# A change to a kernel

A Trainium2 kernel in raw Bass. Each change is traced through the code before it is run; then its result is given, and at the end why.

## The inputs

From the reference program:

~~~python
D_MODEL = 1024
BATCH = 1
SEQ = 512
DEPTH = 2
N_MIXERS = 2
N_HGRN_LAYERS = (DEPTH + 1) // 2
N_DSA_LAYERS = DEPTH // 2
HGRN_EXPAND = 128
HGRN_HEADS = D_MODEL // HGRN_EXPAND
HGRN_DK = HGRN_EXPAND
HGRN_DV = D_MODEL // HGRN_HEADS
HGRN_CHUNK = 32
ATT_HEADS = 16
ATT_HEAD_DIM = D_MODEL // ATT_HEADS
ATT_KV_HEADS = 2
ATT_GROUP = ATT_HEADS // ATT_KV_HEADS
IDX_HEADS = 8
IDX_HEAD_DIM = 64
TOPK_MAX = 256
Q_BLOCK = 128
DSA_SPLITS = (ATT_HEADS * ATT_HEAD_DIM, ATT_KV_HEADS * ATT_HEAD_DIM, ATT_KV_HEADS * ATT_HEAD_DIM,
              IDX_HEADS * IDX_HEAD_DIM, IDX_HEAD_DIM, IDX_HEADS)
DSA_IN_WIDTH = sum(DSA_SPLITS)
REL_BUCKETS = 32
REL_MAX_DIST = 128
D_FF = 2816
CONV_WIDTH = 3
EPS = 1e-6
NEG_BIG = -1e30
TINY = 1e-30
N_MIXERS_2 = 3
GRID_W = 64
N_HEADS = 16
HEAD_DIM = D_MODEL // N_HEADS
N_KV_HEADS = 4
ROPE_THETA = 10000.0
HY_ORDER = 2
HY_EMB_DIM = 33
HY_FILTER_WIDTH = 64
HY_FAST_DECAY = 0.3
HY_SLOW_DECAY = 1.5
HY_TARGET = 1e-2
S5_GROUP = 16
def setup_inputs(seed=0):
    out = dict(first_inputs(seed))
    for name, value in second_inputs(seed + 1).items():
        if name != "x":
            out[name + "_2"] = value
    return out
def setup_inputs(seed=0):
    import zlib
    import numpy as np
    out = dict(_drawn_inputs(seed))
    spreads = {}
    factors = {'rel_bias': 4.501,
     'ffn_conv_b': 3.834,
     'norm1_g_2': 4.652,
     'norm2_g_2': 6.547,
     'final_g_2': 2.957,
     'attn_q_gain_2': 8.0,
     'attn_k_gain_2': 8.0,
     'hy_conv_b_2': 4.749,
     'hy_f_b1_2': 4.105,
     'hy_f_b2_2': 3.017,
     'hy_f_freq_2': 8.0,
     'ffn_conv_b_2': 8.0}
    for name, (base, spread) in spreads.items():
        noise = np.random.default_rng([zlib.crc32(name.encode()), seed]).standard_normal(out[name].shape)
        drawn = base * np.exp(spread * noise) if base else spread * noise
        out[name] = __import__('jax').numpy.asarray(drawn.astype(out[name].dtype))
    for name, factor in factors.items():
        out[name] = (out[name] * factor).astype(out[name].dtype)
    return out
~~~

## The kernel

This version passes the check below. Parts that the changes do not touch are left out, as marked.

~~~python
import math
from contextlib import ExitStack
import numpy as np
import concourse.bass as bass
from concourse import mybir
F = mybir.dt.float32
R = mybir.dt.float32r
ALU = mybir.AluOpType
ACTF = mybir.ActivationFunctionType
AX_X = mybir.AxisListType.X
MUL, ADD, SUB = ALU.mult, ALU.add, ALU.subtract
L = 512
D = 1024
NT = D // 128
# ... lines 15 to 17 left out
EPS = 1e-6
# ... lines 19 to 24 left out
GROUPS = ((0, 4), (4, 8), (8, 11))
ACT_RING = 10
NE, NADA = 4, 7
STAT, OTHER, OB, HB = 7, 3, 3, 7
# ... lines 29 to 46 left out
ADA = {0: (0, 0, 6), 1: (0, 6, 6), 2: (1, 0, 12)}
# ... lines 48 to 55 left out
    at = 0
# ... lines 57 to 66 left out
def shape_constants():
# ... lines 68 to 89 left out
    c["sin"] = np.sin(ang).astype(f32)[:, pair].T
    perm = np.zeros((128, 128), f32)
    i = np.arange(0, 128, 2)
# ... lines 93 to 100 stand in the diff
    fr = np.linspace(1e-4, 15, 16, dtype=f32)
    a2 = (w[:, None] * fr[None, :]).astype(f32)
    z = np.concatenate([tl[:, None], np.cos(a2), -np.sin(a2)], axis=1).astype(f32)
# ... lines 104 to 117 left out
    def then_inc(self, sem, by):
        return self
# ... lines 120 to 124 left out
    def wait_ge(self, sem, value):
        if self.e is not None and self.seen.get(sem, 0) < value:
            self.seen[sem] = value
            self.e.wait_ge(sem, value)
    @property
    def matmul(self):
        return self.e.matmul if self.e else nothing
# ... lines 132 to 135 left out
    def activation(self):
        return self.e.activation if self.e else nothing
# ... lines 138 to 144 left out
    def tensor_tensor(self):
        return self.e.tensor_tensor if self.e else nothing
# ... lines 147 to 150 left out
    def scalar_tensor_tensor(self):
        return self.e.scalar_tensor_tensor if self.e else nothing
# ... lines 153 to 159 left out
    def reciprocal(self):
        return self.e.reciprocal if self.e else nothing
# ... lines 162 to 171 left out
    def memset(self):
        return self.e.memset if self.e else nothing
# ... lines 174 to 180 left out
    def mark(self, name, *events, by=1):
        self.total[name] = self.total.get(name, 0) + by
        for event in events:
            self.value[event] = (name, self.total[name])
        self.newest[name.split("_")[0]] = (name, self.total[name])
        return (self.handles[name] if self.handles else None), by
    def end(self, engine, stage):
        self.value["end", stage, engine] = self.newest[engine]
    def at(self, *event):
        if self.counted is None:
            return None, 0
        name, value = self.counted[event]
        return self.handles[name], value
# ... lines 194 to 199 left out
        placed, at = [], 0
# ... lines 201 to 203 left out
        items.append(dict(key=key, parts=placed, kt=parts[0].shape[1], n=at, i=len(items)))
# ... lines 205 to 264 left out
def build(nc, A, out):
    ctx = ExitStack()
    with ctx:
        names = [0]
        def sb(shape, dt=F, stack=ctx):
            names[0] += 1
            return stack.enter_context(nc.sbuf_tensor(f"sb{names[0]}", list(shape), dt))
        ps = [ctx.enter_context(nc.psum_tensor(f"ps{b}", [128, 512], F)) for b in range(8)]
# ... lines 273 to 278 left out
        ident, ones = sb([128, 128]), sb([128, 128])
        quad = sb([128, 4, L])
        sq, ht = ([quad[:, 2 * i + n, :] for n in range(2)] for i in range(2))
        rb = [sb([128, L]) for _ in range(2)]
        eps, warm = sb([128, 1]), sb([128, 1])
# ... lines 284 to 287 left out
        g1c = sb([128, 8])
# ... lines 289 to 326 left out
        with ExitStack() as st:
            T = Memory()
            T.q = sb([128, 8, L], stack=st)
# ... lines 330 to 336 stand in the diff
            T.PT = [sb([128, 4, L], stack=st), quad]
            T.mx, T.nm, T.sm, T.rs = (sb([128, 8], stack=st) for _ in range(4))
# ... lines 339 to 350 left out
        def v(name, i=0, n=1):
            a, m = VEC[name]
            assert i + n <= m
            return vec[:, a + i:a + i + n]
# ... lines 355 to 373 left out
        def conv_weights(n):
            if n in (0, 1):
                wt = lambda tap, tile: v("cw0", 132 * n + 44 * tap + tile)
                bias = lambda tile: v("cb0", 44 * n + tile)
# ... lines 378 to 394 left out
        mark, at = signals.mark, signals.at
        def pe_program(pe):
            mark, at, end = signals.mark, signals.at, signals.end
            freed = [None] * 8
# ... lines 399 to 414 left out
            def project(sem, key, banks, done, then, tile=None, ready=None, rows=None, cols=(0, 1)):
# ... lines 416 to 423 left out
                for k in rows:
                    for event in ready(k):
                        pe.wait_ge(*at(*event))
                    for j in cols:
                        bk = banks[j]
                        c = slice(128 * j, 128 * j + 128)
                        last = k == it["kt"] - 1
                        m = product(ps[bk][:, :], [((a[:, k, c], b[:, k, c]), tile(k))], k == 0, last)
                        if last:
                            m.then_inc(*mark(sem, done[j], *([("used", key)] if j == 1 else [])))
                            freed[bk] = then[j]
            def project_tokens(key, c0, n, o, tt, ready):
                a, b = w_views(items[key])
                wait_weights(key)
                c = slice(128 * tt, 128 * tt + 128)
                for k in range(NT):
                    for event in ready(k):
# ... lines 441 to 449 stand in the diff
                    for i in ((0, 1) if gain else (0,)):
# ... lines 451 to 457 stand in the diff
                    then = [[("x", r, 2 * n + i)] for i in range(2)]
                    if stats and n == 3:
                        project(sem, keys[n], banks[n % 2], names, then, tile=tile, ready=ready, cols=(0,))
                        squared(4)
                        squared(5)
                        project(sem, keys[n], banks[n % 2], names, then, tile=tile, ready=ready, cols=(1,))
                    else:
                        project(sem, keys[n], banks[n % 2], names, then, tile=tile, ready=ready)
# ... lines 466 to 471 left out
            def begin():
                pe.wait_ge(*at("onehot"))
                pe.wait_ge(*at("rel_bias"))
                for i in range(2):
                    pe.matmul(ps[5 + i][0:16, 0:320], relb[:, :], oh[:, 320 * i:320 * i + 320], start=True, stop=True).then_inc(
                        *mark("pe_begin", ("bias_mm", i)))
                    freed[5 + i] = [("bias", i)]
                pe.wait_ge(*at("ones"))
                pe.wait_ge(*at("ident"))
# ... lines 481 to 487 stand in the diff
                    b = j % 4
# ... lines 489 to 494 left out
            def hgrn():
# ... lines 496 to 515 left out
                def head(h, rows):
# ... lines 517 to 540 left out
                def values(h):
# ... lines 542 to 558 left out
                    m.then_inc(*mark("pe_hgrn", ("o_mm", h)))
                    freed[OB] = [("o", h)]
# ... lines 561 to 567 stand in the diff
                for h in range(8):
                    for i, n in enumerate(ORDER):
                        if h < 7 and i < NT:
                            head(h + 1, (i,))
                        scores(h, n, LEVEL_BANKS[n_level % 4])
# ... lines 573 to 580 stand in the diff
            def ffn(n):
                stage, sem = f"ffn{n}", "pe_ffn"
                ready = lambda k: [("h", stage, k, "hi"), ("h", stage, k, "lo")]
                done, turns = [0], [0]
                r0 = {0: 2, 1: 6, 2: 11, 3: 15}[n]
                def ada_finish(upto):
                    for b in range(done[0], upto):
                        wait_bank(6)
                        pe.wait_ge(*at("ada", n, 8 * b + 7))
                        for i in range(4):
                            c = 4 * b + i
                            m = pe.matmul(ps[6][:, c:c + 1], acc[b % 2][:, 128 * i:128 * i + 128], ones[:, 0:1], start=True, stop=True,
                                          skip_group_check=True)
# ... lines 594 to 600 left out
                def down(gi):
                    q0, q1 = GROUPS[gi]
                    t0 = 2 * q0
                    last = gi == len(GROUPS) - 1
                    residual(sem, r0 + gi, [(stage, "down", gi, j) for j in range(4)], ((0, 1), (4, 5)),
                             lambda k: [("a", n, t0 + k, "hi"), ("a", n, t0 + k, "lo")],
                             tile=lambda k: (N.ah[:, (t0 + k) % ACT_RING, :], N.al[:, (t0 + k) % ACT_RING, :]),
                             stats=last, gain=n == 1)
# ... lines 609 to 624 left out
            def attend(stage, logits, value, M):
                units = UNITS[stage]
                n, sem = len(units), f"pe_{stage}"
                def turn(u):
                    keys = units[u][2]
                    for e in range(2):
                        b = TBANK[e]
                        pe.wait_ge(*at("scaled", stage, u, e))
                        wait_bank(b)
                        for s in range(keys // 128):
                            c = slice(128 * s, 128 * s + 128)
                            m = pe.transpose(ps[b][:, c], M.P[2 * (u % 4) + e][:, c], ident[:, :])
                        m.then_inc(*mark(sem, ("turned", stage, u, e)))
                        freed[b] = [("pt", stage, u, e)]
# ... lines 639 to 664 left out
            def dsa():
# ... lines 666 to 725 left out
                residual("pe_dsa", 5, [("dsa", "out", j) for j in range(4)], ((2, 3), (4, 5)),
# ... lines 727 to 753 stand in the diff
                    turn([2 * g, 2 * g + 1])
                for tt in range(4):
                    b = tt % 2
                    wait_bank(b)
                    project_tokens(("attn", "v"), 0, 256, ps[b][:, 0:256], tt, ready).then_inc(
                        *mark("pe_attn", ("av_mm", tt), *([("used", ("attn", "v"))] if tt == 3 else [])))
                    freed[b] = [("av", tt)]
                for c in range(4):
# ... lines 762 to 767 stand in the diff
                    pe.wait_ge(*at("rot", 4 + j))
                    pe.wait_ge(*at("rot", 3))
# ... lines 770 to 781 left out
            def hyena():
# ... lines 783 to 845 left out
                def invert(i):
                    wait_weights(("hy", "iv"))
                    for ft in range(2):
                        pe.wait_ge(*at("y", i, ft, "hi"))
                        pe.wait_ge(*at("y", i, ft, "lo"))
                        for ct in range(2):
# ... lines 852 to 854 left out
                            for half, (qc, qs) in enumerate(((0, 3), (2, 1))):
                                pairs = [((Y.yh[:, ft, q, cs], Y.yl[:, ft, q, cs]),
                                          (ivh[:, ft, 256 * g:256 * g + 256], ivl[:, ft, 256 * g:256 * g + 256]))
                                         for q, g in ((qc, half), (qs, 2 + half))]
                                m = product(ps[b][:, 256 * half:256 * half + 256], pairs, ft == 0 and half == 0, ft == 1,
                                            skip_group_check=True)
# ... lines 861 to 892 left out
                residual("pe_hy", 14, [("hy", "out", j) for j in range(4)], ((2, 3), (4, 5)),
# ... lines 894 to 899 stand in the diff
                        wait_bank(b)
                        for i in range(4):
                            j = 4 * half + i
                            pe.wait_ge(*at("x", 18, j))
                            m = pe.transpose(ps[b][:, 128 * i:128 * i + 128], x[:, j, 128 * tt:128 * tt + 128], ident[:, :])
                        m.then_inc(*mark("pe_end", ("out_turned", tt, half)))
# ... lines 906 to 926 stand in the diff
            mark, at, end = signals.mark, signals.at, signals.end
            def fence(stage):
                for eng in ("pe", "act", "dve", "pool"):
                    act.wait_ge(*at("end", stage, eng))
            def split(number):
# ... lines 932 to 939 left out
                    act.wait_ge(*at("used", by_number[it["before"]]["key"]))
# ... lines 941 to 951 stand in the diff
                    if shift is None:
                        act.wait_ge(*at("t", stage, j))
                        m = act.activation(hh[:, j, :], t[:, :], ACTF.Copy)
                    else:
                        act.wait_ge(*at("t", stage, j))
                        m = act.activation(hh[:, j, :], t[:, :], ACTF.Identity, bias=mod[:, shift + j:shift + j + 1])
# ... lines 958 to 969 stand in the diff
                    dst = (ht if i else sq)[j % 2]
                    if j >= 2:
                        act.wait_ge(*at("sq_used", r, i, j - 2))
                    act.activation(dst[:, :], x[:, j, :], ACTF.Square, scale=g).then_inc(*mark("act_sq", ("sq", r, i, j)))
# ... lines 974 to 980 left out
            def begin():
                act.dma_start(oh[:, :], A["c_onehot"]).then_inc(*mark("ld_onehot", ("onehot",), by=16))
                act.dma_start(relb[:, :], A["rel_bias"]).then_inc(*mark("ld_relb", ("rel_bias",), by=16))
                act.dma_start(vec[:, :], A["vec"]).then_inc(*mark("ld_vec", ("vec",), by=16))
# ... lines 985 to 991 stand in the diff
                        act.wait_ge(*at("sq0_used", j - 2))
                    act.activation(sq[j % 2][:, :], x[:, j, :], ACTF.Square).then_inc(*mark("act_begin", ("sq0", j)))
                    if j == 3:
                        split(0)
            def hgrn():
                fence("begin")
                act.wait_ge(*at("lb", 0))
                act.activation(lbt[:, 1, :], lbt[:, 0, :], ACTF.Exp).then_inc(*mark("act_hgrn", ("lb", 1)))
# ... lines 1000 to 1011 left out
                def head_inputs(h):
# ... lines 1013 to 1019 left out
                    act.activation(H.K[i][:, :], ps[0][:, :], ACTF.Sigmoid, scale=-1.0).then_inc(*mark("act_hgrn", ("k_raw", h)))
                    act.wait_ge(*at("q_mm", h))
                    act.copy(H.Q[i][:, :], ps[1][:, :]).then_inc(*mark("act_hgrn", ("q", h)))
                    act.wait_ge(*at("lb", 5))
# ... lines 1024 to 1030 stand in the diff
                        act.wait_ge(*at("far_used", h - 1))
                    dst, src = (H.SO[:, 0:512], slice(0, 512)) if n == 8 else (H.SO[:, 512:768], slice(0, 256))
# ... lines 1033 to 1035 left out
                for h in range(8):
# ... lines 1037 to 1045 left out
                    if h >= 2:
                        act.wait_ge(*at("o2_sum", h - 2))
                    act.activation(sq[i][:, :], ps[OB][:, :], ACTF.Square).then_inc(*mark("act_hgrn", ("o2", h)))
                    if h >= 2:
                        act.wait_ge(*at("m_o", h - 2))
                    else:
                        act.wait_ge(*at("h", "hgrn", 6 + h, "lo"))
                    act.activation(ht[i][:, :], ps[OB][:, :], ACTF.Copy, scale=v("gate_norm")).then_inc(*mark("act_hgrn", ("o", h)))
# ... lines 1054 to 1059 stand in the diff
                residual(1, [("hgrn", "out", j) for j in range(4)])
                end("act", "hgrn")
            def ada_load(n, slot):
                if n not in ADA:
                    return
                layer, b0, blocks = ADA[n]
                steps = 8 * blocks // ADA_SLOTS
                first = 0 if slot == 0 else min(steps * (slot - 1) + NADA, 8 * blocks)
# ... lines 1068 to 1073 left out
            def ffn(n, before):
# ... lines 1075 to 1080 left out
                def conv(cv, tile, b, dst, name):
                    wt, bias = cv
# ... lines 1083 to 1140 left out
            def dsa(before):
# ... lines 1142 to 1179 left out
                for c in range(4):
                    for i in range(2):
                        j, b = 2 * c + i, ((0, 1) if c % 2 else (2, 3))[i]
                        act.wait_ge(*at("dq_mm", j))
                        act.activation(S.q[:, j, :], ps[b][:, :], ACTF.Copy, scale=0.125).then_inc(*mark("act_dsa", ("dq", j)))
                    ahead(("dsa", "q", c))
                def soften(u, e):
# ... lines 1187 to 1191 left out
                    act.activation(P, P, ACTF.Exp, bias=S.nm[:, c:c + 1], scale=1.0, accum_out=S.sm[:, c:c + 1]).then_inc(
                        *mark("act_dsa", ("exp", "dsa", u, e)))
                attend("dsa", S, soften)
# ... lines 1195 to 1210 stand in the diff
                waiting = []
                def rotate(n, b, gain):
# ... lines 1213 to 1216 left out
                    act.activation(T.qg[i][:, :], ps[b][:, :], ACTF.Copy, scale=gain).then_inc(*mark("act_attn", ("rot_g", n)))
                    if n >= 2:
                        act.wait_ge(*at("rot_sum", n - 2))
# ... lines 1220 to 1226 stand in the diff
                for g in range(2):
                    turn([2 * g, 2 * g + 1], (0, 1) if g else (2, 3), v("k_gain"))
                    ahead(("attn", "kk", g))
                for tt in range(4):
                    act.wait_ge(*at("av_mm", tt))
                    act.copy(T.V[:, tt, :], ps[tt % 2][:, 0:256]).then_inc(*mark("act_attn", ("av", tt)))
# ... lines 1233 to 1245 left out
            def hyena(before):
# ... lines 1247 to 1334 left out
                    act.activation(hh[:, j, :], Y.u[:, j, :], ACTF.Copy).then_inc(*mark("act_h", ("h", "hy_o", j, "hi")))
# ... lines 1336 to 1366 stand in the diff
            mark, at, end = signals.mark, signals.at, signals.end
            def fence(stage):
                for eng in ("pe", "act", "dve", "pool"):
                    dve.wait_ge(*at("end", stage, eng))
            def step(*name):
                return mark("dve_step", name)
            def split_low(number):
                if number >= len(by_number):
                    return
                it = by_number[number]
                n, w = it["kt"] * it["n"], it["w"]
                dve.wait_ge(*at("hi", it["key"]))
                dve.tensor_tensor(wl[w][:, 0:n], raw[it["r"]][:, 0:n], wh[w][:, 0:n].bitcast(F), SUB).then_inc(*mark("dve_lo", ("lo", it["key"])))
            def ahead(key):
                after = items[key]["i"] + NW
                if after < len(by_number) and not by_number[after]["special"]:
                    split_low(after)
# ... lines 1384 to 1391 stand in the diff
                    if j >= 2:
                        dve.wait_ge(*at("h", stage, j - 2, "hi"))
                        dve.wait_ge(*at("h", stage, j - 2, "lo"))
                    dve.scalar_tensor_tensor(t[:, :], x[:, j, :], gain(j), ps[STAT][:, :], MUL, MUL).then_inc(*mark("dve_h", ("t", stage, j)))
                    dve.wait_ge(*at("h", stage, j, "hi"))
                    high = hh[:, j, :].bitcast(F)
                    if shift is None:
                        m = dve.tensor_tensor(hl[:, j, :], t[:, :], high, SUB)
                    else:
                        m = dve.scalar_tensor_tensor(hl[:, j, :], t[:, :], mod[:, shift + j:shift + j + 1], high, ADD, SUB)
                    m.then_inc(*mark("dve_h", ("h", stage, j, "lo")))
                    if j == 1 and within:
# ... lines 1404 to 1417 stand in the diff
                        j, b = 2 * n + i, banks[n % 2][i]
# ... lines 1419 to 1424 left out
                        m.then_inc(*mark("dve_x", ("x", r, j)))
# ... lines 1426 to 1434 left out
                    dve.tensor_copy(x[:, j, :], ps[j % 4][:, :]).then_inc(*mark("dve_x", ("x", 0, j)))
                split_low(0)
            def hgrn():
# ... lines 1438 to 1492 left out
                def head_output(h):
                    i = h % 2
                    dve.wait_ge(*at("o", h))
# ... lines 1496 to 1503 stand in the diff
                    dve.tensor_scalar(H.P[i][:, :], H.P[i][:, :], lbt[:, 3, h:h + 1], lbt[:, 2, h:h + 1], MUL, ADD).then_inc(
# ... lines 1505 to 1507 left out
                    for k, n in enumerate(ORDER):
                        if n is not None:
# ... lines 1510 to 1521 stand in the diff
                residual(1, ((2, 3), (4, 5)), [("hgrn", "out", j) for j in range(4)])
                end("dve", "hgrn")
            def ffn(n, before):
# ... lines 1525 to 1527 left out
                scale = None if n < 2 else scale_of(stage)
                fence(before)
                def conv(cv, tile, b, dst, name):
                    dve.wait_ge(*at(name + "_0", n, tile))
                    found = taps(dst, ps[b], offset)
                    for k, (tap, o, i) in enumerate(found):
                        last = k == len(found) - 1
# ... lines 1535 to 1673 left out
            def end_and_modulated():
                dve.wait_ge(*at("mod", 0))
                dve.tensor_scalar(g1c[:, :], mod[:, 8:16], 1.0, None, ADD).then_inc(*step("g1", "attn", 0))
                dve.wait_ge(*at("g1", "attn", 0))
# ... lines 1678 to 1703 stand in the diff
                    dve.tensor_tensor(T.t2[i][:, :], ps[b2][:, :], T.sin[:, :], MUL).then_inc(*mark("dve_attn", ("rot_sin", n)))
                    dve.tensor_tensor(T.qg[i][:, :], T.qg[i][:, :], T.cos[:, :], MUL).then_inc(*mark("dve_attn", ("rot_cos", n)))
                    dve.wait_ge(*at("rot_cos", n))
                    dve.tensor_tensor(T.t2[i][:, :], T.t2[i][:, :], T.qg[i][:, :], ADD).then_inc(*mark("dve_attn", ("rot_t", n)))
                def rotate_end(n):
                    i = n % 2
# ... lines 1710 to 1716 stand in the diff
                        rotate_end(n)
                    for n in waiting["middle"]:
                        rotate_middle(n)
                    waiting["end"], waiting["middle"] = waiting["middle"], new
# ... lines 1721 to 1738 left out
            def hyena(before):
# ... lines 1740 to 1825 left out
                    dve.tensor_tensor(dst[:, 2, :], e[:, 0:256], ps[bB][:, 0:256], SUB).then_inc(*step(name, "cos", i, ft))
# ... lines 1827 to 1901 left out
                dve.tensor_tensor(hl[:, 6, :], Y.u[:, 6, :], hh[:, 6, :].bitcast(F), SUB).then_inc(*mark("dve_h", ("h", "hy_o", 6, "lo")))
# ... lines 1903 to 1909 stand in the diff
                fence("ffn3")
                for tt in range(4):
                    dve.wait_ge(*at("out_turned", tt, 1))
# ... lines 1913 to 1933 stand in the diff
            mark, at, end = signals.mark, signals.at, signals.end
            def fence(stage):
                for eng in ("pe", "act", "dve", "pool"):
                    pool.wait_ge(*at("end", stage, eng))
            def low(dst, src, high, sem, name):
                pool.wait_ge(*at(*name, "hi"))
# ... lines 1940 to 1946 stand in the diff
                def ones_for(h):
# ... lines 1948 to 1956 left out
            def scale(stage, M):
# ... lines 1958 to 2017 left out
        def sp_program(sp):
# ... lines 2019 to 2049 left out
            sp.wait_ge(*at("bias", 0))
            sp.wait_ge(*at("bias", 1))
# ... lines 2052 to 2057 left out
            load("cmin", S.cmin[:, :], A["c_cmin"])
            load("cadd", S.cadd[:, :], A["c_cadd"])
# ... lines 2060 to 2066 stand in the diff
            fence("ffn2")
            load("w1", Y.w1[:, :], A["hy_f_w1_2"][0])
# ... lines 2069 to 2152 left out
~~~

## The check

Each version is built for the chip and then run in the instruction-level simulator with its race detector on. The run must end, and the outputs must be finite and agree with the reference within bounds. A version can fail by a data race, a semaphore race, a deadlock, NaN or inf, wrong values, a read of memory that it has not written, or a refusal by the build. The simulator fills memory that was never written with NaN and refuses most reads of bytes that still belong to an earlier tile.

## Change 1, to the kernel above

~~~diff
--- before.py
+++ after.py
@@ -93,8 +93,6 @@
     perm[i + 1, i] = -1.0
     perm[i, i + 1] = 1.0
     c["perm"] = perm
-    g = np.arange(128) // 64
-    c["pairs"] = (g[:, None] == g[None, :]).astype(f32)
     order = np.concatenate([np.arange(0, L, 2), np.arange(1, L, 2)])
     tl = np.linspace(0.0, 1.0, L, dtype=f32)
     w = (f32(2.0 * math.pi) * np.arange(L, dtype=f32) / f32(L)).astype(f32)
@@ -330,7 +328,7 @@
             T.kr = sb([128, 4, L], stack=st)
             T.V = sb([128, 4, 256], stack=st)
             T.cos, T.sin = sb([128, L], stack=st), sb([128, L], stack=st)
-            T.perm, T.pairs = sb([128, 128], stack=st), sb([128, 128], stack=st)
+            T.perm = sb([128, 128], stack=st)
             T.qg = [sb([128, L], stack=st) for _ in range(2)]
             T.t2 = [sb([128, L], stack=st) for _ in range(2)]
             T.P = [sb([128, L], stack=st) for _ in range(4)] + T.qg + T.t2
@@ -441,9 +439,20 @@
                         pe.wait_ge(*at(*event))
                     m = product(o, [((hh[:, k, c], hl[:, k, c]), (a[:, k, c0:c0 + n], b[:, k, c0:c0 + n]))], k == 0, k == NT - 1)
                 return m
-            def sums(bank, squares, over, first, last):
-                return pe.matmul(ps[bank][:, :], over[:, :], squares[:, :], start=first, stop=last)
-            def normalise(stage):
+            def sums(bank, squares, first, last):
+                for tt in range(4):
+                    m = pe.matmul(ps[bank][32 * tt:32 * tt + 32, 0:128], ones[:, 0:32], squares[:, 128 * tt:128 * tt + 128],
+                                  start=first, stop=last, skip_group_check=True)
+                return m
+            def spread(bank, i, name):
+                pe.wait_ge(*at("inverse", *name))
+                for tt in range(4):
+                    p = slice(32 * tt, 32 * tt + 32)
+                    m = pe.matmul(ps[bank][:, 128 * tt:128 * tt + 128], ones[p, :], rb[i][p, 0:128], start=True, stop=True,
+                                  skip_group_check=True)
+                m.then_inc(*mark("pe_stat", ("spread", *name)))
+            def normalise(stage, i):
+                spread(STAT, i, (stage,))
                 freed[STAT] = [("t", stage, 7)]
             def residual(sem, r, keys, banks, ready, tile=None, stats=True, gain=False):
                 def squared(j):
@@ -451,7 +460,7 @@
                         if j == 0:
                             wait_bank((STAT, OTHER)[i])
                         pe.wait_ge(*at("sq", r, i, j))
-                        sums((STAT, OTHER)[i], (ht if i else sq)[j % 2], ones, j == 0, j == NT - 1).then_inc(
+                        sums((STAT, OTHER)[i], (ht if i else sq)[j % 2], j == 0, j == NT - 1).then_inc(
                             *mark("pe_stat", ("sq_used", r, i, j), *([("stat", r, i)] if j == NT - 1 else [])))
                 for n in range(4):
                     names = [("res", r, 2 * n + i) for i in range(2)]
@@ -481,7 +490,7 @@
                 for j in range(NT + 2):
                     if j >= 2:
                         pe.wait_ge(*at("sq0", j - 2))
-                        sums(STAT, sq[j % 2], ones, j == 2, j == NT + 1).then_inc(
+                        sums(STAT, sq[j % 2], j == 2, j == NT + 1).then_inc(
                             *mark("pe_begin", ("sq0_used", j - 2), *([("stat", 0, 0)] if j == NT + 1 else [])))
                     if j >= NT:
                         continue
@@ -561,7 +570,9 @@
                 def head_sums(h):
                     wait_bank(HB)
                     pe.wait_ge(*at("o2", h))
-                    sums(HB, sq[h % 2], ones, True, True).then_inc(*mark("pe_hgrn", ("o2_sum", h)))
+                    sums(HB, sq[h % 2], True, True).then_inc(*mark("pe_hgrn", ("o2_sum", h)))
+                def head_spread(h):
+                    spread(HB, (h + 1) % 2, ("head", h))
                     freed[HB] = [("m", h)]
                 head(0, None)
                 n_level = 0
@@ -573,8 +584,11 @@
                         n_level += 1
                         if i == 3 and h:
                             head_sums(h - 1)
+                        if i == 6 and h:
+                            head_spread(h - 1)
                     values(h)
                 head_sums(7)
+                head_spread(7)
                 residual("pe_hgrn", 1, [("hgrn", "out", j) for j in range(4)], ((2, 3), (4, 5)),
                          lambda k: [("h", "mix", k, "hi"), ("h", "mix", k, "lo")])
                 end("pe", "hgrn")
@@ -727,27 +741,45 @@
                          lambda k: [("h", "dsa_o", k, "hi"), ("h", "dsa_o", k, "lo")])
                 end("pe", "dsa")
             def end_and_modulated():
+                spread(STAT, 1, ("attn",))
                 freed[STAT] = [("t", "attn", 7)]
-                freed[OTHER] = [("mean", "attn")]
+                spread(OTHER, 0, ("final",))
+                freed[OTHER] = [("x", 9, 7)]
             def attention():
                 ready = lambda k: [("h", "attn", k, "hi"), ("h", "attn", k, "lo")]
-                waiting = []
+                waiting = dict(middle=[], end=[])
                 def rotate_middle(n):
                     b1, b2 = ((4, 5), (6, 7))[n % 2]
                     wait_bank(b1)
-                    for name in ("cos", "sin", "perm", "pairs"):
+                    for name in ("cos", "sin", "perm"):
                         pe.wait_ge(*at(name))
                     pe.wait_ge(*at("rot_sq", n))
-                    sums(b1, sq[n % 2], T.pairs, True, True).then_inc(*mark("pe_attn", ("rot_sum", n)))
-                    freed[b1] = [("rot", n)]
+                    for e in range(2):
+                        for half in range(2):
+                            p = 64 * e + 32 * half
+                            m = pe.matmul(ps[b1][p:p + 32, 0:256], ones[64 * e:64 * e + 64, 0:32], sq[n % 2][64 * e:64 * e + 64, 256 * half:256 * half + 256],
+                                          start=True, stop=True, skip_group_check=True)
+                    m.then_inc(*mark("pe_attn", ("rot_sum", n)))
                     pe.wait_ge(*at("rot_g", n))
                     wait_bank(b2)
                     pe.matmul(ps[b2][:, :], T.perm[:, :], T.qg[n % 2][:, :], start=True, stop=True).then_inc(*mark("pe_attn", ("rot_perm", n)))
                     freed[b2] = [("rot_sin", n)]
+                def rotate_end(n):
+                    b1 = ((4, 5), (6, 7))[n % 2][0]
+                    pe.wait_ge(*at("inverse", "rot", n))
+                    for e in range(2):
+                        for half in range(2):
+                            p = slice(64 * e + 32 * half, 64 * e + 32 * half + 32)
+                            m = pe.matmul(ps[b1][64 * e:64 * e + 64, 256 * half:256 * half + 256], ones[p, 0:64], rb[n % 2][p, 0:256],
+                                          start=True, stop=True, skip_group_check=True)
+                    m.then_inc(*mark("pe_stat", ("spread", "rot", n)))
+                    freed[b1] = [("rot", n)]
                 def turn(new):
-                    for n in waiting:
+                    for n in waiting["end"]:
+                        rotate_end(n)
+                    for n in waiting["middle"]:
                         rotate_middle(n)
-                    waiting[:] = new
+                    waiting["end"], waiting["middle"] = waiting["middle"], new
                 for g in range(2):
                     project("pe_attn", ("attn", "kk", g), (0, 1) if g else (2, 3), [("rot_mm", 2 * g + i) for i in range(2)],
                             [[("rot_sq", 2 * g + i)] for i in range(2)], ready=ready)
@@ -762,6 +794,7 @@
                     project("pe_attn", ("attn", "q", c), (0, 1) if c % 2 else (2, 3), [("rot_mm", 4 + 2 * c + i) for i in range(2)],
                             [[("rot_sq", 4 + 2 * c + i)] for i in range(2)], ready=ready)
                     turn([4 + 2 * c, 5 + 2 * c])
+                turn([])
                 turn([])
                 def logits(u):
                     j, tt, keys = UNITS["attn"][u]
@@ -894,6 +927,7 @@
                          lambda k: [("h", "hy_o", k, "hi"), ("h", "hy_o", k, "lo")])
                 end("pe", "hy")
             def finish():
+                spread(STAT, 1, ("final2",))
                 for tt in range(4):
                     for half in range(2):
                         b = (2 * tt + half) % 4
@@ -906,21 +940,21 @@
                         freed[b] = [("out", tt, half)]
             begin()
             end("pe", "begin")
-            normalise("hgrn")
+            normalise("hgrn", 0)
             hgrn()
-            normalise("ffn0")
+            normalise("ffn0", 1)
             ffn(0)
-            normalise("dsa")
+            normalise("dsa", 0)
             dsa()
-            normalise("ffn1")
+            normalise("ffn1", 1)
             ffn(1)
             end_and_modulated()
             attention()
-            normalise("ffn2")
+            normalise("ffn2", 0)
             ffn(2)
-            normalise("hy")
+            normalise("hy", 1)
             hyena()
-            normalise("ffn3")
+            normalise("ffn3", 0)
             ffn(3)
             finish()
         def act_program(act):
@@ -941,11 +975,10 @@
                 act.activation(wh[w][:, 0:n], raw[it["r"]][:, 0:n], ACTF.Copy).then_inc(*mark("act_hi", ("hi", it["key"])))
             def ahead(key):
                 split(items[key]["i"] + NW)
-            def factor(bank, n, done, name):
+            def rms(i, bank, n, done, name, width=128):
                 act.wait_ge(*at(*done))
-                act.activation(ps[bank][:, :], ps[bank][:, :], ACTF.Ln, bias=eps[:, 0:1], scale=1.0 / n).then_inc(*mark("act_stat", ("log", *name)))
-                act.wait_ge(*at("log", *name))
-                act.activation(ps[bank][:, :], ps[bank][:, :], ACTF.Exp, scale=-0.5).then_inc(*mark("act_stat", ("factor", *name)))
+                act.activation(rb[i][:, 0:width], ps[bank][:, 0:width], ACTF.Sqrt, bias=eps[:, 0:1], scale=1024.0 / n).then_inc(
+                    *mark("act_stat", ("rms", *name)))
             def shifted(stage, shift, then=None):
                 for j in range(NT):
                     t = ht[j % 2]
@@ -958,12 +991,12 @@
                     m.then_inc(*mark("act_h", ("h", stage, j, "hi")))
                     if j == 3 and then:
                         ahead(then)
-            def normalise(stage, r, then, shift=None):
-                factor(STAT, D, ("stat", r, 0), (stage,))
+            def normalise(stage, i, r, then, shift=None):
+                rms(i, STAT, D, ("stat", r, 0), (stage,))
                 shifted(stage, shift, then)
             def squares(r, j, gain):
                 if j == 4:
-                    act.activation(warm[:, :], eps[:, :], ACTF.Ln).then_inc(*mark("act_stat"))
+                    act.activation(warm[:, :], eps[:, :], ACTF.Sqrt).then_inc(*mark("act_stat"))
                 for i in ((0, 1) if gain else (0,)):
                     g = v("final_norm", j) if i else 1.0
                     act.wait_ge(*at("x", r, j))
@@ -985,7 +1018,7 @@
                 act.wait_ge(*at("eps"))
                 act.wait_ge(*at("vec"))
                 act.activation(cact[:, :], v("c", 0, 8), ACTF.Silu).then_inc(*mark("act_stat", ("cact",)))
-                act.activation(warm[:, :], eps[:, :], ACTF.Ln).then_inc(*mark("act_stat"))
+                act.activation(warm[:, :], eps[:, :], ACTF.Sqrt).then_inc(*mark("act_stat"))
                 for j in range(NT):
                     act.wait_ge(*at("x", 0, j))
                     if j >= 2:
@@ -1024,7 +1057,7 @@
                     act.wait_ge(*at("k_raw", h))
                     act.activation(H.K[i][:, :], H.K[i][:, :], ACTF.Copy, scale=lbt[:, 3, h:h + 1]).then_inc(*mark("act_hgrn", ("k", h)))
                 def head_rms(h):
-                    factor(HB, 128, ("o2_sum", h), ("head", h))
+                    rms((h + 1) % 2, HB, 128, ("o2_sum", h), ("head", h))
                 def collect(h, n):
                     act.wait_ge(*at("scores", h, n))
                     if h:
@@ -1054,6 +1087,7 @@
                     if h < 7:
                         ahead(("hgrn", "fq", h + 1))
                 head_rms(7)
+                act.wait_ge(*at("spread", "head", 7))
                 for j in range(NT):
                     act.wait_ge(*at("m", j))
                     act.activation(hh[:, j, :], H.M[:, j, :], ACTF.Copy).then_inc(*mark("act_h", ("h", "mix", j, "hi")))
@@ -1195,16 +1229,10 @@
                 residual(5, [("dsa", "out", j) for j in range(4)])
                 end("act", "dsa")
             def end_and_modulated():
-                one, two = rb[0][:, :], rb[1][:, :]
-                act.wait_ge(*at("stat", 8, 0))
-                act.activation(one, ps[STAT][:, :], ACTF.Ln, bias=eps[:, 0:1], scale=1.0 / D).then_inc(*mark("act_stat", ("log", "final")))
-                act.wait_ge(*at("log", "final"))
-                act.activation(two, one, ACTF.Exp, scale=-1.0).then_inc(*mark("act_stat", ("square", "final")))
+                rms(0, STAT, D, ("stat", 8, 0), ("final",))
                 act.wait_ge(*at("mean", "attn"))
-                act.activation(ps[STAT][:, :], two, ACTF.Ln, bias=eps[:, 0:1], scale=1.0 / D).then_inc(*mark("act_stat", ("log", "attn")))
-                act.wait_ge(*at("logs", "attn"))
-                act.activation(ps[STAT][:, :], ps[STAT][:, :], ACTF.Exp, scale=-0.5).then_inc(*mark("act_stat", ("factor", "attn")))
-                act.activation(two, one, ACTF.Exp, scale=-0.5).then_inc(*mark("act_stat", ("factor", "final")))
+                act.activation(rb[1][:, 0:128], rb[1][:, 0:128], ACTF.Sqrt, bias=eps[:, 0:1], scale=1024.0 * 1024.0 / D).then_inc(
+                    *mark("act_stat", ("rms", "attn")))
                 shifted("attn", 0, ("ffn1", "down", len(GROUPS) - 1, 3))
             def attention(before):
                 fence(before)
@@ -1220,7 +1248,7 @@
                     act.activation(sq[i][:, :], ps[b][:, :], ACTF.Square).then_inc(*mark("act_attn", ("rot_sq", n)))
                 def turn(new, banks, gain):
                     for n in waiting:
-                        factor(((4, 5), (6, 7))[n % 2][0], 64, ("rot_sum", n), ("rot", n))
+                        rms(n % 2, ((4, 5), (6, 7))[n % 2][0], 64, ("rot_sum", n), ("rot", n), 256)
                     waiting[:] = new
                     for i, n in enumerate(new):
                         rotate(n, banks[i], gain)
@@ -1336,31 +1364,31 @@
                 residual(14, [("hy", "out", j) for j in range(4)])
                 end("act", "hy")
             def finish():
-                factor(STAT, D, ("stat", 17, 0), ("final2",))
+                rms(1, STAT, D, ("stat", 17, 0), ("final2",))
                 fence("ffn3")
                 for tt in range(4):
                     act.wait_ge(*at("out_turned", tt, 0))
                     act.copy(ot[:, tt, 0:512], ps[(2 * tt) % 4][:, :]).then_inc(*mark("act_end", ("out", tt, 0)))
             begin()
             end("act", "begin")
-            factor(STAT, D, ("stat", 0, 0), ("hgrn",))
+            rms(0, STAT, D, ("stat", 0, 0), ("hgrn",))
             split(1)
             shifted("hgrn", None)
             split(2)
             hgrn()
-            normalise("ffn0", 1, ("hgrn", "out", 3))
+            normalise("ffn0", 1, 1, ("hgrn", "out", 3))
             ffn(0, "hgrn")
-            normalise("dsa", 4, ("ffn0", "down", len(GROUPS) - 1, 3))
+            normalise("dsa", 0, 4, ("ffn0", "down", len(GROUPS) - 1, 3))
             dsa("ffn0")
-            normalise("ffn1", 5, ("dsa", "out", 3))
+            normalise("ffn1", 1, 5, ("dsa", "out", 3))
             ffn(1, "dsa")
             end_and_modulated()
             attention("ffn1")
-            normalise("ffn2", 10, ("attn", "out", 3), 24)
+            normalise("ffn2", 0, 10, ("attn", "out", 3), 24)
             ffn(2, "attn")
-            normalise("hy", 13, ("ffn2", "down", len(GROUPS) - 1, 3), 48)
+            normalise("hy", 1, 13, ("ffn2", "down", len(GROUPS) - 1, 3), 48)
             hyena("ffn2")
-            normalise("ffn3", 14, ("hy", "out", 3), 72)
+            normalise("ffn3", 0, 14, ("hy", "out", 3), 72)
             ffn(3, "hy")
             finish()
         def dve_program(dve):
@@ -1384,8 +1412,11 @@
             def low(dst, src, high, sem, name):
                 dve.wait_ge(*at(*name, "hi"))
                 dve.tensor_tensor(dst, src, high.bitcast(F), SUB).then_inc(*mark(sem, (*name, "lo")))
+            def inverse(i, name, width=128):
+                dve.wait_ge(*at("rms", *name))
+                dve.reciprocal(rb[i][:, 0:width], rb[i][:, 0:width]).then_inc(*mark("dve_stat", ("inverse", *name)))
             def shifted(stage, r, gain, shift, then=None, within=None):
-                dve.wait_ge(*at("factor", stage))
+                dve.wait_ge(*at("spread", stage))
                 for j in range(NT):
                     t = ht[j % 2]
                     dve.wait_ge(*at("x", r, j))
@@ -1404,14 +1435,17 @@
                         within()
                     if j == 3 and then:
                         ahead(then)
-            def modulated(stage, r, layer, gain, first, then):
+            def normalise(stage, i, r, gain, shift=None, then=None, within=None):
+                inverse(i, (stage,))
+                shifted(stage, r, gain, shift, then, within)
+            def modulated(stage, i, r, layer, gain, first, then):
                 base = 48 * layer + 8 * first
                 dve.wait_ge(*at("mod", 2 if layer else 1))
                 dve.tensor_scalar(g1c[:, :], mod[:, base + 8:base + 16], 1.0, None, ADD).then_inc(*step("g1", stage, 0))
                 dve.wait_ge(*at("g1", stage, 0))
                 dve.tensor_tensor(g1c[:, :], g1c[:, :], v(gain, 8 * layer, 8), MUL).then_inc(*step("g1", stage, 1))
                 dve.wait_ge(*at("g1", stage, 1))
-                shifted(stage, r, lambda j: g1c[:, j:j + 1], base, then)
+                normalise(stage, i, r, lambda j: g1c[:, j:j + 1], base, then)
             def residual(r, banks, keys, scale=None, stats=True):
                 for n in range(4):
                     for i in range(2):
@@ -1496,8 +1530,10 @@
                     dve.wait_ge(*at("g", h))
                     dve.tensor_tensor(H.M[:, h, :], H.M[:, h, :], ht[i][:, :], MUL).then_inc(*mark("dve_hgrn", ("m_o", h)))
                     dve.wait_ge(*at("m_o", h))
-                    dve.wait_ge(*at("factor", "head", h))
+                    dve.wait_ge(*at("spread", "head", h))
                     dve.tensor_tensor(H.M[:, h, :], H.M[:, h, :], ps[HB][:, :], MUL).then_inc(*mark("dve_hgrn", ("m", h)))
+                def head_inverse(h):
+                    inverse((h + 1) % 2, ("head", h))
                 for h in range(8):
                     i = h % 2
                     dve.wait_ge(*at("f", h))
@@ -1510,12 +1546,15 @@
                             level(h, n)
                         if k >= LAG:
                             collect(h, ORDER[k - LAG])
+                        if k == 3 and h:
+                            head_inverse(h - 1)
                         if k == 4:
                             ahead(("hgrn", "fq", h))
                         if k == 6 and h:
                             head_output(h - 1)
                     for n in ORDER[-LAG:]:
                         collect(h, n)
+                head_inverse(7)
                 head_output(7)
                 for j in range(NT):
                     low(hl[:, j, :], H.M[:, j, :], hh[:, j, :], "dve_h", ("h", "mix", j))
@@ -1678,26 +1717,32 @@
                 dve.tensor_tensor(g1c[:, :], g1c[:, :], v("norm1", 0, 8), MUL).then_inc(*step("g1", "attn", 1))
                 dve.wait_ge(*at("g1", "attn", 1))
                 dve.tensor_tensor(g1c[:, :], g1c[:, :], v("final_norm", 0, 8), MUL).then_inc(*step("g1", "attn", 2))
-                two = rb[1][:, :]
+                one, two = (rb[i][:, 0:128] for i in range(2))
+                inverse(0, ("final",))
+                dve.wait_ge(*at("inverse", "final"))
                 dve.wait_ge(*at("stat", 8, 1))
-                dve.wait_ge(*at("square", "final"))
-                dve.tensor_tensor(two, two, ps[OTHER][:, :], MUL).then_inc(*mark("dve_stat", ("mean", "attn")))
-                dve.wait_ge(*at("log", "attn"))
-                dve.tensor_tensor(ps[STAT][:, :], rb[0][:, :], ps[STAT][:, :], ADD).then_inc(*mark("dve_stat", ("logs", "attn")))
+                dve.tensor_tensor(two, one, ps[OTHER][:, 0:128], MUL).then_inc(*step("mean", "half"))
+                dve.wait_ge(*at("mean", "half"))
+                dve.tensor_tensor(two, two, one, MUL).then_inc(*mark("dve_stat", ("mean", "attn")))
+                dve.wait_ge(*at("rms", "attn"))
+                dve.reciprocal(two, two).then_inc(*step("second"))
+                dve.wait_ge(*at("second"))
+                dve.scalar_tensor_tensor(two, two, 32.0, one, MUL, MUL).then_inc(*mark("dve_stat", ("inverse", "attn")))
                 dve.wait_ge(*at("g1", "attn", 2))
                 shifted("attn", 8, lambda j: g1c[:, j:j + 1], 0, ("ffn1", "down", len(GROUPS) - 1, 3))
-                dve.wait_ge(*at("factor", "final"))
+                dve.wait_ge(*at("spread", "final"))
                 for j in range(NT):
-                    dve.scalar_tensor_tensor(x[:, j, :], x[:, j, :], v("final_norm", j), rb[1][:, :], MUL, MUL).then_inc(*mark("dve_x", ("x", 9, j)))
+                    dve.scalar_tensor_tensor(x[:, j, :], x[:, j, :], v("final_norm", j), ps[OTHER][:, :], MUL, MUL).then_inc(*mark("dve_x", ("x", 9, j)))
             def attention(before):
                 fence(before)
                 waiting = dict(middle=[], end=[])
                 def rotate_middle(n):
                     i = n % 2
                     b2 = ((4, 5), (6, 7))[i][1]
+                    inverse(i, ("rot", n), 256)
                     dve.wait_ge(*at("rot_perm", n))
                     if n == 0:
-                        for name in ("cos", "sin", "perm", "pairs"):
+                        for name in ("cos", "sin", "perm"):
                             dve.wait_ge(*at(name))
                     if n >= 2:
                         dve.wait_ge(*at("rot", n - 2))
@@ -1710,7 +1755,7 @@
                     b1 = ((4, 5), (6, 7))[i][0]
                     dst = T.kr[:, n, :] if n < 4 else T.q[:, n - 4, :]
                     dve.wait_ge(*at("rot_t", n))
-                    dve.wait_ge(*at("factor", "rot", n))
+                    dve.wait_ge(*at("spread", "rot", n))
                     dve.tensor_tensor(dst, T.t2[i][:, :], ps[b1][:, :], MUL).then_inc(*mark("dve_attn", ("rot", n)))
                 def turn(new):
                     for n in waiting["end"]:
@@ -1903,7 +1948,8 @@
                 residual(14, ((2, 3), (4, 5)), [("hy", "out", j) for j in range(4)], scale_of("hy"))
                 end("dve", "hy")
             def finish():
-                dve.wait_ge(*at("factor", "final2"))
+                inverse(1, ("final2",))
+                dve.wait_ge(*at("spread", "final2"))
                 for j in range(NT):
                     dve.wait_ge(*at("x", 17, j))
                     dve.scalar_tensor_tensor(x[:, j, :], x[:, j, :], v("final2", j), ps[STAT][:, :], MUL, MUL).then_inc(*mark("dve_x", ("x", 18, j)))
@@ -1913,21 +1959,21 @@
                     dve.tensor_copy(ot[:, tt, 512:1024], ps[(2 * tt + 1) % 4][:, :]).then_inc(*mark("dve_end", ("out", tt, 1)))
             begin()
             end("dve", "begin")
-            shifted("hgrn", 0, lambda j: v("attn_norm", j), None, within=lambda: split_low(1))
+            normalise("hgrn", 0, 0, lambda j: v("attn_norm", j), within=lambda: split_low(1))
             hgrn()
-            shifted("ffn0", 1, lambda j: v("ffn_norm", j), None, ("hgrn", "out", 3))
+            normalise("ffn0", 1, 1, lambda j: v("ffn_norm", j), None, ("hgrn", "out", 3))
             ffn(0, "hgrn")
-            shifted("dsa", 4, lambda j: v("attn_norm", 8 + j), None, ("ffn0", "down", len(GROUPS) - 1, 3))
+            normalise("dsa", 0, 4, lambda j: v("attn_norm", 8 + j), None, ("ffn0", "down", len(GROUPS) - 1, 3))
             dsa("ffn0")
-            shifted("ffn1", 5, lambda j: v("ffn_norm", 8 + j), None, ("dsa", "out", 3))
+            normalise("ffn1", 1, 5, lambda j: v("ffn_norm", 8 + j), None, ("dsa", "out", 3))
             ffn(1, "dsa")
             end_and_modulated()
             attention("ffn1")
-            modulated("ffn2", 10, 0, "norm2", 3, ("attn", "out", 3))
+            modulated("ffn2", 0, 10, 0, "norm2", 3, ("attn", "out", 3))
             ffn(2, "attn")
-            modulated("hy", 13, 1, "norm1", 0, ("ffn2", "down", len(GROUPS) - 1, 3))
+            modulated("hy", 1, 13, 1, "norm1", 0, ("ffn2", "down", len(GROUPS) - 1, 3))
             hyena("ffn2")
-            modulated("ffn3", 14, 1, "norm2", 3, ("hy", "out", 3))
+            modulated("ffn3", 0, 14, 1, "norm2", 3, ("hy", "out", 3))
             ffn(3, "hy")
             finish()
         def pool_program(pool):
@@ -1940,7 +1986,7 @@
                 pool.tensor_tensor(dst, src, high.bitcast(F), SUB).then_inc(*mark(sem, (*name, "lo")))
             def begin():
                 pool.memset(ones[:, :], 1.0).then_inc(*mark("pool_begin", ("ones",)))
-                pool.memset(eps[:, :], EPS).then_inc(*mark("pool_begin", ("eps",)))
+                pool.memset(eps[:, :], 1024 * EPS).then_inc(*mark("pool_begin", ("eps",)))
             def hgrn():
                 fence("begin")
                 pool.wait_ge(*at("scratch"))
@@ -2060,7 +2106,7 @@
             w1 = items["attn", "kk", 0]["i"]
             weights(w0 + 6, w1 + 6)
             fence("ffn1")
-            for name, t in (("cos", T.cos), ("sin", T.sin), ("perm", T.perm), ("pairs", T.pairs)):
+            for name, t in (("cos", T.cos), ("sin", T.sin), ("perm", T.perm)):
                 load(name, t[:, :], A[f"c_{name}"])
             w2 = items["hy", "in", 0]["i"]
             weights(w1 + 6, w2 + 6)
~~~

### Trace

1. Hunks in order:
- Constants: `c["pairs"]` removed; `T.pairs` (SBUF, 128 fp32 columns) removed.
- PE `sums`: four matmuls into `ps[bank][32*tt:32*tt+32, 0:128]`. New `spread`: four matmuls from `rb[i][p, 0:128]` to `ps[bank][:, 128*tt:...]`, on `pe_stat`. `normalise(stage, i)`.
- PE residual and begin: calls lose `over`.
- PE hgrn: `head_sums` (bank 7) and `head_spread` at i == 6, plus one after the loop.
- PE `end_and_modulated`: spreads of banks 7 and 3; `freed[OTHER]` becomes `("x", 9, 7)`.
- PE attention: `rotate_middle` sums by quarters, `rotate_end`, a two-deep `waiting`, a second `turn([])`.
- PE finish and main: `spread(STAT, 1, ...)`, indices 0 and 1.
- ACT: `factor` becomes `rms` (Sqrt, bank to `rb[i]`); warm-ups use Sqrt; a wait on `("spread", "head", 7)`; end, attention, finish and main follow.
- DVE: `inverse`, `normalise`, `head_inverse` at k == 3, the new combined factor, x 9 from bank 3, rotation, finish, main.
- Pool: `eps` is 1024*EPS. SP: no load of `pairs`.

2. Arithmetic of the plain norm. `sums` leaves, in each of 32 rows of quadrant tt, the column sums S for tokens 128tt to 128tt+127. `rms` gives sqrt(1024*S/n + 1024*EPS) = 32*r. `inverse` gives 1/(32r). `spread` multiplies by `ones[p, :]` over 32 rows: 32/(32r) = 1/r on all 128 partitions, in columns 128tt onward. For n = D and n = 128 this is the old factor.

3. Arithmetic of the end norm. `one` = 1/(32 r1). `two` = one*one*S2 = S2/(1024 r1^2). Sqrt with scale 1024*1024/D and bias 1024*EPS gives 32*r2. Reciprocal, then times 32.0 times `one`, gives 1/(32 r1 r2). The spread makes 1/(r1 r2). `final` spreads `rb[0]` to 1/r1, which x 9 uses. Closed.

4. Rotation. For e, half: rows 64e to 64e+63 of `sq` are summed into quadrant p = 64e+32half, columns 0:256. For e=1, half=1, p is 96 and the tokens are 256:512. `rms` has width 256 and n = 64. `rotate_end` contracts rows p..p+31 with `ones[p, 0:64]` into partitions 64e..64e+63, columns 256half. Both heads and both halves are covered, so all [128, 512] is written before DVE multiplies by `ps[b1][:, :]`.

5. Do the written-bits survive? In `sums`, each tt has `start=first` on its own quadrant. The Trainium skill's PSUM page says `first_mm` clears the bank only on the quadrants the matmul writes, so tt=1 at j=0 does not disturb tt=0, and j=1 accumulates on every quadrant. In `spread`, four `start=True` matmuls share a bank and quadrants; each clears the bits of the others but not data, nothing accumulates, and `ada_finish` writes columns `c:c+1` of `ps[6]` in the same form. Closed by the disjoint columns.

6. Are the four row tiles of `spread` safe? `ones[p, :]` at 0, 32, 64, 96 selects four row tiles, all writing one bank over all quadrants, with no semaphore between them. The same page says different row tiles may not access one bank at the same time, and that two such writes into one bank × quadrant raise a collision on silicon. `rotate_end` does it too: half 0 and half 1 use rows 64e and 64e+32 and write the same partitions. The writes have disjoint bytes, and the TensorE page says MATMULs start and complete in program order. Thus this is no byte-level race, but a bank hazard on the chip. Whether the simulator models concurrency of row tiles is not settled by any printed line. This stays open as the main risk.

7. Operand legality. Start partitions 0/32/64/96 are the ones the TensorE page allows for rows and outputs. K=32, M=128, N=128; K=64, M=32, N=256; K=32, M=64, N=256 all fit a bank. `rms` reads PSUM and writes SBUF fp32. The new DVE operations take at most one PSUM input: `ps[OTHER][:, 0:128]` with `one`. Legal.

8. WAR on `rb`. hgrn uses 0; head h uses (h+1)%2: head 0 writes `rb[1]`, head 1 `rb[0]`, head 7 `rb[0]`. ACT's rms of head h waits `("o2_sum", h)`, which PE issues after `head_spread(h-2)`, and matmuls complete in order. ffn0 uses 1, last read by head 6; dsa 0, ffn1 1, final 0, attn 1, ffn2 0, hy 1, ffn3 0, final2 1. In each case ACT, or for attn DVE, waits a `stat` later on PE than the older spread. In rotation, rms n waits `rot_sum` n, issued after `rotate_end(n-2)` in the same turn. Other users of `rb` in omitted lines cannot be excluded.

9. Reads of PSUM before the overwrite. Bank 7 at the end: rms reads it, then `inverse final`, the mean, `inverse attn`, then PE's `spread(STAT, 1, ("attn",))`. Bank 3 is read by DVE in `("mean", "half")`, before `inverse attn`, so the following `spread(OTHER, 0, ...)` is ordered although its own wait has a lower value. x 9 then frees bank 3, and PE's first attention project into (2, 3) waits `("x", 9, 7)`.

10. Deadlock in hgrn? Head 1: PE does scores for i=3, `head_sums(0)`; ACT rms; DVE at k=3 `head_inverse(0)`; PE at i=6 `spread`; DVE at k=6 `head_output(0)`, after `level` and `collect` of that k. PE's i=6 scores need at most levels issued before that output. The ACT place of `head_rms(h-1)` is left out; the printed lines show no cycle. Head 7: sums, rms, inverse, spread, output follow one another, and ACT's new wait on spread 7 comes after its `head_rms(7)`.

11. Deadlock in rotation? Turn k on PE: end of pair k-2, then middle of pair k-1. End n needs `inverse` n, made by DVE in turn k-1 from ACT's rms of turn k-1. Middle n waits bank b1, freed by `("rot", n-2)`, set just before in `rotate_end`; DVE runs its ends first in that turn. The last pair 10, 11 gets its middle in the first `turn([])` and its end in the second. The six `new` lists cover 0 to 11. No cycle.

12. Modulated stages. DVE waits `("mod", 1)` or `("mod", 2)` before `inverse`, and PE now waits for that inverse. `ADA` has keys 0, 1, 2 and `ada_finish` is inside PE's ffn, which runs before the normalise concerned. No cycle visible.

13. Names and neighbours. `("inverse", *name)` and `("spread", *name)` match on both sides; `("second",)` is marked by `step("second")`. Same-engine DVE chains carry waits: `inverse final`, `mean half`, `rms attn`, `second`. The waits for `pairs` go with its load on PE, DVE and SP. `eps` has its printed uses only in `rms`, the end Sqrt and warm-ups.

14. Weighing. Values, orders, buffers and pipelines close. The riskiest new access is the set of four row-tile matmuls into one bank in `spread`. Their disjoint columns and in-order completion close the data order, while the hardware bank hazard could count as a data race if the check models it. A refusal of partition 96 is less likely. The forecast is a pass, with the bank conflict as the leading alternative.

Verdict before the run: it passes the check (chance of passing: 69 in 100).

### Result

The version failed with a data race.

~~~text
PsumBankConflict: PSUM bank conflict (core 0): PE WRITE(ps7) and the earlier PE WRITE(ps7) both use PSUM bank 7, partitions 0-31, and nothing orders them: the earlier instruction is PE instruction #67 and engine PE is only synchronized with PE instructions through #66. PSUM collision: two Tensor Engine matmuls from different row tiles (stationary operands at SBUF partitions 0 and 32, tiling mode 32x128) write the same PSUM bank quadrant (partitions 0-127 and 0-127) without ordering. The PE array runs different row tiles of one tiling mode concurrently; on trn2 this is NRT error 1004 (PSUM_COLLISION) at 4 or more fp32 columns per matmul and silently wrong sums at 1-2 columns.
Prior Instruction I-9465 :  PE Matmult wait:S[dve_stat]>=1 out=[dt.float32@ps7_set:[[512, 128], [1, 128]]] in=[dt.float32@sb17_set:[[512, 32], [1, 128]], dt.float32@sb15_set:[[128, 32], [1, 128]]] start_tensor_calc=True stop_tensor_calc=True tile_size=(32, 128) tile_position=(0, 0) 
Current Instruction I-9466 :  PE Matmult out=[dt.float32@ps7_set+128:[[512, 128], [1, 128]]] in=[dt.float32@sb17_set+16384:[[512, 32], [1, 128]], dt.float32@sb15_set+4096:[[128, 32], [1, 128]]] start_tensor_calc=True stop_tensor_calc=True tile_size=(32, 128) tile_position=(32, 0) 
~~~

## Trying a fix

Step 6 found this: `spread` sends row tiles into one bank unordered. The message names PE writes I-9465 and I-9466 to `ps7`, tile positions (0, 0) and (32, 0), with PE synchronized only through #66. Each must await its predecessor, likewise in `rotate_end`; `rotate_middle` also mixes row tiles in a bank.

~~~diff
--- before.py
+++ after.py
@@ -449,7 +449,9 @@
                 for tt in range(4):
                     p = slice(32 * tt, 32 * tt + 32)
+                    if tt:
+                        pe.wait_ge(*at("spread_part", tt - 1, *name))
                     m = pe.matmul(ps[bank][:, 128 * tt:128 * tt + 128], ones[p, :], rb[i][p, 0:128], start=True, stop=True,
                                   skip_group_check=True)
-                m.then_inc(*mark("pe_stat", ("spread", *name)))
+                    m.then_inc(*mark("pe_stat", ("spread", *name) if tt == 3 else ("spread_part", tt, *name)))
             def normalise(stage, i):
                 spread(STAT, i, (stage,))
@@ -758,7 +760,9 @@
                         for half in range(2):
                             p = 64 * e + 32 * half
+                            if e and not half:
+                                pe.wait_ge(*at("rot_part", n))
                             m = pe.matmul(ps[b1][p:p + 32, 0:256], ones[64 * e:64 * e + 64, 0:32], sq[n % 2][64 * e:64 * e + 64, 256 * half:256 * half + 256],
                                           start=True, stop=True, skip_group_check=True)
-                    m.then_inc(*mark("pe_attn", ("rot_sum", n)))
+                        m.then_inc(*mark("pe_attn", ("rot_sum", n) if e else ("rot_part", n)))
                     pe.wait_ge(*at("rot_g", n))
                     wait_bank(b2)
@@ -771,7 +775,10 @@
                         for half in range(2):
                             p = slice(64 * e + 32 * half, 64 * e + 32 * half + 32)
+                            part = 2 * e + half
+                            if part:
+                                pe.wait_ge(*at("spread_part", part - 1, "rot", n))
                             m = pe.matmul(ps[b1][64 * e:64 * e + 64, 256 * half:256 * half + 256], ones[p, 0:64], rb[n % 2][p, 0:256],
                                           start=True, stop=True, skip_group_check=True)
-                    m.then_inc(*mark("pe_stat", ("spread", "rot", n)))
+                            m.then_inc(*mark("pe_stat", ("spread", "rot", n) if part == 3 else ("spread_part", part, "rot", n)))
                     freed[b1] = [("rot", n)]
                 def turn(new):
~~~

Every matmul of `spread` and `rotate_end` now waits for its predecessor's completion, and `rotate_middle` waits between its two row tiles. The waits look only backwards in PE's own order, so they add no cycle. Counts on `pe_stat` and `pe_attn` grow, but the waits take recounted values from `at`. The values stay as traced. A second fault may have been hidden, since the first run stopped at the first `spread`; left-out users of `rb` are the main doubt. Chance of passing: 80 in 100.

The patched version passed the check.

The patch adds only waits and the marks that they need, so the run bears out the cause for the pair in `spread` that the message names. The first run did not reach `rotate_end`; that it had the same fault follows from its printed lines. Neither version was run on a chip. Some order is more than the message's quadrant rule needs: "Each must await its predecessor, likewise in `rotate_end`" is too strong, since e=0 and e=1 write different quadrants. The wait in `rotate_middle` likewise joins separate quadrants. The vendor's guide that the Trainium skill's PSUM page quotes keeps different row tiles from accessing one bank at the same time, without naming quadrants, so these waits keep to that wider rule.

## Why change 1 failed

The Trainium skill's PSUM page decides the case: two row tiles of one tiling mode need ordering before they write one bank × quadrant, whichever columns they touch. It measured the error at 4 or more fp32 columns per matmul, and each matmul here writes 128, so a chip can be expected to raise the collision too. Before the change `sums` contracted over all 128 rows, a single row tile, and the factor was made without a second matmul, so these sums held no such pair.

The trace in hindsight. Step 6 had the fault and the rule, but left it open as a "bank hazard on the chip" because no printed line settled whether the simulator models it. The statement of the check names a data race without saying whether a PSUM bank conflict counts as one; the run shows that it does.

Step 14 kept it as the leading alternative, but let "disjoint columns and in-order completion" outweigh it. The bank rule ignores columns, and different row tiles run concurrently; finishing in program order does not keep their writes apart in time.

Step 5's comparison with `ada_finish` holds for the written-bits alone: those matmuls use all 128 rows of `acc` and `ones[:, 0:1]`, one row tile, so they say nothing about this hazard. The arithmetic of steps 2 to 4 is kept by the patched version, which passed.

To carry over. When matmuls of one tiling mode contract over different row tiles, that is, over fewer than 128 rows from different start partitions among 0, 32, 64 and 96, check that any two of them that write the same PSUM bank and quadrant have a completion wait, directly or through a chain, or an explicit drain between them; disjoint columns and issue order do not replace it.
